# A change to a kernel

A Trainium2 kernel in raw Bass. Each change is traced through the code before it is run; then its result is given, and at the end why.

## The inputs

From the reference program:

~~~python
D_MODEL = 1024
BATCH = 1
SEQ = 512
DEPTH = 2
DEC_BATCH = 8
DEC_SEQ = 4
PAST_LEN = 4096
PAGE_SIZE = 128
N_EVEN = (DEPTH + 1) // 2
N_ODD = DEPTH // 2
N_VMIX = max(N_ODD - 1, 0)
MIX_A = D_MODEL // 2
H_A = 4
DV_A = MIX_A // H_A
DK_A = DV_A // 2
KA_DIM = H_A * DK_A
GK_RANK = 16
GK_NORM = 16.0
MIX_B = D_MODEL - MIX_A
H_B = 4
DV_B = MIX_B // H_B
N_B = 128
KB_DIM = H_B * N_B
SPLIT_SIZES = (KA_DIM, KA_DIM, MIX_A, MIX_A, GK_RANK, KB_DIM, KB_DIM, MIX_B, MIX_B)
IN_EVEN = sum(SPLIT_SIZES)
CHUNK = 64
LB_FLOOR = 1e-20
N_C = 64
H_C = D_MODEL // N_C
D_DECAY_LORA = 64
D_AAA_LORA = 64
D_MV_LORA = 32
D_GATE_LORA = 128
FFN_DIM = -(-8 * D_MODEL // (3 * 256)) * 256
PLE_DIM = 256
RMS_EPS = 1e-6
GN_EPS = 64e-5
kernel_name = 'gla_hgrn2_rwkv7_hybrid_step'
~~~

The reference program's inputs, by name, type and shape:

~~~text
x_prompt: float32 [1, 512, 1024]
x_sample: float32 [8, 4, 1024]
p_prompt: float32 [2, 1, 512, 256]
p_sample: float32 [2, 8, 4, 256]
state_gla: float32 [1, 8, 4, 64, 128]
state_hgrn: float32 [1, 8, 4, 128, 128]
state_rwkv: float32 [1, 8, 16, 64, 64]
state_shift: float32 [1, 8, 1024]
norm_mix: float32 [2, 1024]
norm_ffn: float32 [2, 1024]
norm_ple: float32 [2, 1024]
norm_final: float32 [1024]
w_in_even: float32 [1, 1024, 3600]
w_gk2: float32 [1, 16, 256]
b_gk: float32 [1, 256]
gla_norm: float32 [1, 128]
hgrn_gamma: float32 [1, 512]
hgrn_norm: float32 [1, 128]
w_out_even: float32 [1, 1024, 1024]
rw_mu: float32 [1, 6, 1024]
rw_wr: float32 [1, 1024, 1024]
rw_wk: float32 [1, 1024, 1024]
rw_wv: float32 [1, 1024, 1024]
rw_wo: float32 [1, 1024, 1024]
rw_w0: float32 [1, 1024]
rw_w1: float32 [1, 1024, 64]
rw_w2: float32 [1, 64, 1024]
rw_a0: float32 [1, 1024]
rw_a1: float32 [1, 1024, 64]
rw_a2: float32 [1, 64, 1024]
rw_v0: float32 [0, 1024]
rw_v1: float32 [0, 1024, 32]
rw_v2: float32 [0, 32, 1024]
rw_g1: float32 [1, 1024, 128]
rw_g2: float32 [1, 128, 1024]
rw_kk: float32 [1, 1024]
rw_ka: float32 [1, 1024]
rw_rk: float32 [1, 16, 64]
rw_lnw: float32 [1, 1024]
rw_lnb: float32 [1, 1024]
w_ffn_gate: float32 [2, 1024, 2816]
w_ffn_up: float32 [2, 1024, 2816]
w_ffn_down: float32 [2, 2816, 1024]
w_ple: float32 [2, 256, 1024]
w_ple_gate: float32 [2, 1024, 1024]
~~~

## The kernel

This version passes the check below. Parts that the changes do not touch are left out, as marked.

~~~python
from contextlib import ExitStack
import numpy as np
import concourse.bass as bass
from concourse import mybir
F32 = mybir.dt.float32
F32R = mybir.dt.float32r
ACT = mybir.ActivationFunctionType
ALU = mybir.AluOpType
ds = bass.ds
P = 128
D = 1024
KT = D // P
# ... lines 13 to 16 left out
TH = T // 2
FFN = 2816
FT = FFN // P // 2
PLE = 256
RMS_EPS = 1e-6
HA, DKA, HB, NBK, DV = 4, 64, 4, 128, 128
# ... lines 23 to 35 left out
    def done(self, step):
        self.n += 1
        assert (self.name, step) not in self.seen, (self.name, step)
        self.seen[self.name, step] = self.n
        return self.sem, 1
# ... lines 41 to 44 left out
    def at(self, step):
        if self.known is not None:
            return self.sem, self.known[self.name, step]
        return self.sem, 1
# ... lines 49 to 51 left out
VCOL = {}
# ... lines 53 to 99 left out
def trunk(nc, a, o, known, seen, stop=99):
    ctx = ExitStack()
    with ctx:
# ... lines 103 to 112 left out
        hT = sb("hT", [P, KT, T])
        xs_byte = (nc.sbuf_base + 31) // 32 * 32
        xs = sb("x_split", [P, 2 * KT * T], F32R)
        xh = xs[:, 0:KT * T].rearrange("p (k t) -> p k t", k=KT)
        xl = xs[:, KT * T:2 * KT * T].rearrange("p (k t) -> p k t", k=KT)
# ... lines 118 to 121 left out
        ones = sb("ones", [P, P])
        vec = sb("vectors", [P, 2, P])
        eps = sb("epsilons", [P, 3])
        eps_rms, eps_gn, bias17 = eps[:, 0:1], eps[:, 1:2], eps[:, 2:3]
# ... lines 126 to 129 left out
        ps = ctx.enter_context(nc.psum_tensor("ps", [P, 8, 512], F32))
        def col(name, i=0):
            half, at, _ = VCOL[name]
# ... lines 133 to 136 left out
        mm_ok = [sem("productA"), sem("productB")]
        bank_free = [sem("banksA_read"), sem("banksB_read")]
# ... lines 139 to 155 left out
        base = mix_byte
        hid = nc.alloc_sbuf_tensor_at("hidden_split", [P, 2, FT, T], F32R, offset=base)
        ple = nc.alloc_sbuf_tensor_at("ple_split", [P, 2, PLE // P, T], F32R, offset=base + 4 * 2 * FT * T)
        MIXF = 2 * FT * T + 2 * (PLE // P) * T
# ... lines 160 to 178 left out
        used = {}
# ... lines 180 to 185 left out
        def each(eng, n, name, body, first=0):
            if n - first > 2:
                with eng.Fori(first, n - 1) as i:
                    body(i, False)
            else:
                for i in range(first, n - 1):
                    body(i, False)
            if n > first:
                body(n - 1, True)
# ... lines 195 to 210 left out
        def act_head(act, name, s, i):
            use, kt = used[name][s] + i, stages[name][1][s][4]
            act.wait_ge(raw_in[s], 16 * use + 16)
            act.wait_ge(mm_ok[s], use)
            act.activation(wh[:, s, 0:kt * P], raw[:, s, 0:kt * P], ACT.Copy).then_inc(head_ok[s], 1)
        def dve_rest(dve, name, s, i):
            use, kt = used[name][s] + i, stages[name][1][s][4]
            dve.wait_ge(head_ok[s], use + 1)
            dve.tensor_tensor(wl[:, s, 0:kt * P], raw[:, s, 0:kt * P], wh[:, s, 0:kt * P].bitcast(F32),
                              ALU.subtract).then_inc(rest_ok[s], 1)
        def ahead(split, eng, name, s, i, last):
            if not last:
                split(eng, name, s, i + 1)
                return
            at = order.index(name) + 1
            while at < len(order) and len(stages[order[at]][1]) <= s:
                at += 1
            if at < len(order):
                split(eng, order[at], s, 0)
        def token_halves(name):
            return (slice(0, TP // 2), slice(TP // 2, T)) if name in ("rw_r", "rw_v") else (slice(0, TH), slice(TH, T))
        def unit_products(pe, name, i, s, ready=None, freed=False, between=None):
            _, _, _, _, kt, (uh, ul) = stages[name][1][s]
            use = used[name][s] + i
            pe.wait_ge(head_ok[s], use + 1)
            pe.wait_ge(rest_ok[s], use + 1)
            pe.wait_ge(bank_free[s], use)
            for k in range(kt):
                if ready is not None:
                    ready(pe, k)
                for w, x, first in ((wh, uh, True), (wh, ul, False), (wl, uh, False)):
                    for h, half in enumerate(token_halves(name)):
                        mm = pe.matmul(ps[:, 2 * s + h, 0:half.stop - half.start], w[:, s, k * P:(k + 1) * P],
                                       x[:, k, half], start=first and k == 0, stop=k == kt - 1 and w is wl)
                if freed and k < kt - 1:
                    mm.then_inc(x_free, 1)
# ... lines 247 to 253 stand in the diff
                    unit_products(pe, name, i, s, freed=freed and last and s == len(units) - 1)
# ... lines 255 to 261 stand in the diff
            return ps[:, 2 * s:2 * s + 2, 0:TH]
        def two(ap):
            return ap.rearrange("p (h t) -> p h t", h=2)
        def cols(at, *shape):
            n = int(np.prod(shape))
            ap = mix[:, at:at + n]
            if len(shape) == 2:
                return ap.rearrange("p (a b) -> p a b", a=shape[0])
            if len(shape) == 3:
                return ap.rearrange("p (a b c) -> p a b c", a=shape[0], b=shape[1])
            return ap
        xtok = cols(0, 5, D)
        vrow = cols(5 * D, 2, P)
# ... lines 275 to 279 left out
        vtok = cols(34 * T, 5, D)
        ktok = cols(0, 5, KTILES * P)
        soft = cols(34 * T + 5 * D, KTILES, T)
        pT = cols(34 * T + 5 * D + 5 * KTILES * P, 8, 5, CE)
# ... lines 284 to 288 left out
        vtok4 = cols(34 * T + 4 * D, 2, DV)
        ktok4 = cols(4 * KTILES * P, 2, P)
        lrT = cols(34 * T + 5 * D, T)
        wgk2 = cols(34 * T + 5 * D + 3300, HA * DKA)
        lbs = cols(34 * T + 5 * D + 5 * KTILES * P + 2500, 40)
        alias = nc.alloc_sbuf_tensor_at("even_scratch", [P, 8704], F32, offset=xs_byte)
        state = [alias[:, at:at + 768].rearrange("p (k v) -> p k v", k=KTILES) for at in (0, 7936, 4864)]
        sst = [alias[:, 768:1792], alias[:, 1792:2816]] + [cols(34 * T + 5 * D + i * NB * DV, NB * DV) for i in range(3)]
# ... lines 297 to 316 left out
        def act_embed(act):
# ... lines 318 to 320 left out
            act.dma_start(ones[:, :], a["ident"][:, P:2 * P]).then_inc(*E0.dma.loaded("o"))
            act.dma_start(tab[:, 0:7 * CE + T + NB + TS], a["even_tables"]).then_inc(*E0.dma.loaded("t"))
            for half, table in enumerate((VEC0, VEC1)):
                at = 0
                for name, n in table:
# ... lines 326 to 335 left out
                    act.dma_start(vrow[at:at + n, half, :], flat).then_inc(
# ... lines 337 to 366 left out
        sq_ok, sum_ok = sem("norm_square"), sem("norm_sum")
# ... lines 368 to 374 left out
        def clear_sum(dve, n):
            dve.memset(n.sum, 0.0).then_inc(sum_ok, 1)
        def square(act, n, s, t):
            act.wait_ge(sum_ok, t + n.sums)
            act.activation(n.sq[:, s, :], hT[:, ds(t, 1), :].rearrange("p one t -> p (one t)"),
                           ACT.Square).then_inc(sq_ok, 1)
        def add_squares(dve, n, s, t):
            dve.wait_ge(sq_ok, t + (n.squares + 1))
            dve.wait_ge(sum_ok, t + (n.sums + 1))
            dve.tensor_tensor(n.sum, n.sum, n.sq[:, s, :], ALU.add).then_inc(sum_ok, 1)
        def act_norm(act, n):
            s = n.s
            if n.number is None:
                act.wait_ge(*E0.dve.at("vec"))
                for k in range(KT):
                    if k >= 2:
                        act.wait_ge(*s.dve.at(f"sum{k - 2}"))
                    act.activation(n.sq[:, k % 2, :], hT[:, k, :], ACT.Square).then_inc(*s.act.done(f"sq{k}"))
            act.wait_ge(*s.pe.at("mean"))
            act.activation(two(n.rs), ps[:, 4:6, 0:TH], ACT.Ln, bias=eps_rms, scale=1.0 / D).then_inc(*s.act.done("ln"))
            act.wait_ge(*s.act.at("ln"))
            act.activation(n.rs, n.rs, ACT.Exp, scale=-0.5).then_inc(*s.act.done("rstd"))
            if n.out is None:
                for i in range(2):
                    act.wait_ge(mm_ok[i], used[n.before][i])
                for k in range(KT):
                    act.wait_ge(*(s.dve if k % 2 == 0 else s.pool).at(f"y{k}"))
                    act.activation(xh[:, k, :], n.y[:, k % 3, :], ACT.Copy, scale=n.gain(k)).then_inc(*s.act.done(f"h{k}"))
        def scaled(eng, signal, n, k):
# ... lines 404 to 407 left out
            if k >= 3:
                eng.wait_ge(*n.s.dve.at(f"l{k - 3}"))
            eng.tensor_tensor(n.y[:, k % 3, :], hT[:, k, :], n.rs, ALU.mult).then_inc(*signal.done(f"y{k}"))
        def dve_norm(dve, n):
            s = n.s
            for k in range(KT if n.number is None else 0):
                dve.wait_ge(*s.act.at(f"sq{k}"))
                if k == 0:
                    dve.tensor_copy(n.sum, n.sq[:, 0, :]).then_inc(*s.dve.done("sum0"))
                else:
                    dve.wait_ge(*s.dve.at(f"sum{k - 1}"))
                    dve.tensor_tensor(n.sum, n.sum, n.sq[:, k % 2, :], ALU.add).then_inc(*s.dve.done(f"sum{k}"))
            dve.wait_ge(*s.act.at("rstd"))
            if n.out is not None:
# ... lines 422 to 426 left out
            for k in range(KT):
                dve.wait_ge(*s.act.at(f"h{k}"))
                dve.scalar_tensor_tensor(out=xl[:, k, :], in0=n.y[:, k % 3, :], scalar=n.gain(k),
                                         in1=xh[:, k, :].bitcast(F32), op0=ALU.mult, op1=ALU.subtract).then_inc(
# ... lines 431 to 434 left out
        def pool_norm(pool, n):
            if n.out is None:
                pool.wait_ge(*n.s.act.at("rstd"))
                for k in range(1, KT, 2):
                    scaled(pool, n.s.pool, n, k)
        def pe_norm(pe, n):
            s = n.s
            if n.number is None:
                pe.wait_ge(*s.dve.at(f"sum{KT - 1}"))
            else:
                pe.wait_ge(sum_ok, n.sums + 9)
            for h in range(2):
                mm = pe.matmul(ps[:, 4 + h, 0:TH], ones[:, :], n.sum[:, h * TH:(h + 1) * TH], start=True, stop=True)
            mm.then_inc(*s.pe.done("mean"))
        def tile_ready(n):
            def ready(pe, k):
                pe.wait_ge(*n.s.dve.at(f"l{k}"))
            return ready
# ... lines 453 to 458 stand in the diff
        E3 = Section("even_scores")
        E4 = Section("even_chunks")
        E5 = Section("even_gate")
        K40 = float(2.0 ** 40)
        even_units = [(name, i, s, i == stages[name][0] - 1) for name in
                      ("f_b", "gk", "k_a", "q_a", "q_b", "v_a", "i_b", "g_a", "g_b")
                      for i in range(stages[name][0]) for s in range(len(stages[name][1]))]
        value_tile = {u: u - 13 for u in range(13, 21)}
        job_after = {13: 0, 14: 1, 17: 2, 18: 3, 20: 4, 22: 5, 24: 6, 26: 7}
        steps_after = {10: 2, 11: 2, 12: 2, 15: 3, 16: 3, 18: 1, 19: 5, 20: 1, 21: 5, 22: 1, 23: 5, 24: 1, 25: 5}
        def row_group(h):
            return 32 * (0, 2, 1, 3, 0, 1, 2, 3)[h]
        def pe_even_in(pe):
            for u, (name, i, s, last) in enumerate(even_units):
                between = (lambda: value_rows(pe, u - 1)) if u - 1 in value_tile else None
                unit_products(pe, name, i, s, tile_ready(norm0) if u == 0 else None, between=between)
                if u == 5:
                    pe.wait_ge(bank_free[0], used["k_a"][0])
                    pe.wait_ge(*E1.dma.at("wgk2"))
                    for k in range(2):
                        for h in range(2):
                            mm = pe.matmul(ps[:, 4 + 2 * k + h, 0:TH], wgk2[0:16, k * P:(k + 1) * P],
                                           lrT[0:16, h * TH:(h + 1) * TH], start=True, stop=True)
# ... lines 482 to 493 left out
        def act_even_in(act):
            act.dma_start(wgk2[0:16, :], a["w_gk2"][0]).then_inc(*E1.dma.loaded("wgk2"))
            decay, exps = act_decay(act), act_scores(act)
            for u, (name, i, s, last) in enumerate(even_units):
                act.wait_ge(mm_ok[s], used[name][s] + i + 1)
                if name == "gk":
                    act.activation(two(lrT)[0:16], out2(s)[0:16], ACT.Copy).then_inc(bank_free[s], 1)
                elif name == "q_b":
                    act.activation(two(qq[:, 2 + 2 * i + s, :]), out2(s), ACT.Copy).then_inc(bank_free[s], 1)
                elif u in value_tile:
                    t = value_tile[u]
                    act.activation(two(vT[:, t, :]), out2(s), ACT.Copy).then_inc(*E1.act.done(f"v{t}"))
                elif name in ("g_a", "g_b"):
                    t = 2 * i + s + (4 if name == "g_b" else 0)
                    act.activation(two(gate[:, t, :]), out2(s), ACT.Copy).then_inc(bank_free[s], 1)
# ... lines 509 to 511 left out
                if u in value_tile:
# ... lines 513 to 515 left out
                    act.activation(vtok4[row_group(t):row_group(t) + TS, t // 4, :], ps[0:TS, 2 * s + 1, 0:P],
                                   ACT.Copy).then_inc(bank_free[s], 1)
# ... lines 518 to 522 left out
        def dve_even_in(dve):
            decay, factor = dve_decay(dve), dve_factors(dve)
            for u, (name, i, s, last) in enumerate(even_units):
                if name in ("f_b", "k_a", "q_a"):
                    dve.wait_ge(mm_ok[s], used[name][s] + i + 1)
                if name == "f_b":
                    dve.tensor_copy(two(lg[:, 2 + 2 * i + s, :]), out2(s)).then_inc(bank_free[s], 1)
                if name == "k_a":
                    dve.tensor_copy(two(kk[:, s, :]), out2(s)).then_inc(bank_free[s], 1)
                if name == "q_a":
                    dve.tensor_scalar(two(qq[:, s, :]), out2(s), DKA ** -0.5, None, ALU.mult).then_inc(bank_free[s], 1)
# ... lines 534 to 554 left out
        def dve_decay(dve):
# ... lines 556 to 567 left out
            for s in range(2):
                dve.wait_ge(bank_free[s], used["k_a"][s])
# ... lines 570 to 572 left out
            dve.wait_ge(*E2.act.at("ln"))
# ... lines 574 to 586 left out
            for t in range(4):
                dve.tensor_scalar(soft[:, 2 + t, :], lg[:, 2 + t, :], lb_c[:, t:t + 1], None, ALU.subtract).then_inc(
# ... lines 589 to 615 left out
        def act_decay(act):
            act.wait_ge(*E2.dve.at("g0"))
            act.activation(lb_e, lb_t, ACT.Exp).then_inc(*E2.act.done("ge"))
# ... lines 619 to 621 left out
            act.activation(lb_1m, lb_om, ACT.Ln).then_inc(*E2.act.done("l1m"))
            yield
            act.wait_ge(*E2.dve.at("abs"))
            act.activation(soft, soft, ACT.Exp, scale=-1.0).then_inc(*E2.act.done("e"))
            yield
            act.wait_ge(*E2.act.at("e"))
            act.activation(soft, soft, ACT.Ln, bias=1.0).then_inc(*E2.act.done("ln"))
            yield
            act.wait_ge(*E2.dve.at("kz"))
            act.activation(kk[:, 2:6, :], kk[:, 2:6, :], ACT.Exp).then_inc(*E2.act.done("kb"))
            yield
            act.wait_ge(*E2.dve.at("abs2"))
            act.activation(soft[:, 2:6, :], soft[:, 2:6, :], ACT.Exp, scale=-1.0).then_inc(*E2.act.done("e2"))
            yield
            act.wait_ge(*E2.act.at("e2"))
            act.activation(soft[:, 2:6, :], soft[:, 2:6, :], ACT.Ln, bias=1.0).then_inc(*E2.act.done("ln2"))
            yield
            for s in range(2):
                act.wait_ge(bank_free[s], used["v_a"][s])
            act.activation(qq[:, 2:6, :], qq[:, 2:6, :], ACT.Silu).then_inc(*E2.act.done("qs"))
# ... lines 642 to 648 left out
        def pool_scores(pool):
            for n, (kt, level) in enumerate(steps):
# ... lines 651 to 658 left out
                pool.tensor_tensor(e[:, :, 1, :], b[:, :, 1, :], mid, ALU.subtract).then_inc(*E3.pool.done(f"e{n}"))
# ... lines 660 to 670 left out
        def dve_factors(dve):
            for s in range(2):
                dve.wait_ge(bank_free[s], used["q_b"][s])
# ... lines 674 to 764 left out
        gla_out, hgrn_out, out_sem = sem("gla_sample_out"), sem("hgrn_sample_out"), sem("outputs_out")
# ... lines 766 to 892 left out
        def pe_norm_sums(pe, first):
            pe.wait_ge(*E5.act.at(f"sq{first}"))
            for h in range(first, first + 4):
                if h >= 2:
                    pe.wait_ge(*E5.act.at(f"m{h - 2}"))
                pe.matmul(ps[:, 3 + 4 * (h % 2), 0:TP], ones[:, :], factor[:, h, :], start=True, stop=True).then_inc(
                    *E5.pe.done(f"m{h}"))
        def act_chunks(act):
# ... lines 901 to 910 left out
            for s in range(2):
                act.wait_ge(bank_free[s], used["w_out"][s])
            act.activation(gate, gate, ACT.Silu).then_inc(*E4.act.done("gate"))
            for c in range(NCE):
                act.wait_ge(*E4.pe.at(f"o{c}"))
                act.activation(oT[:, :, c * CE:(c + 1) * CE], ps[:, o_bank(c), :].rearrange("p (h t) -> p h t", h=8),
                               ACT.Copy).then_inc(*E4.act.done(f"o{c}"))
                if c == 3:
                    act.wait_ge(*E4.pe.at(f"si{KTILES - 1}"))
                    for i in range(2):
                        act.activation(iv[i], ps[:, 4 * i, :], ACT.Copy).then_inc(*E4.act.done(f"iv{i}"))
                if c == 5:
# ... lines 923 to 925 left out
                    act.activation(oT[:, :, TP:T], out, ACT.Copy).then_inc(*E4.act.done("os"))
# ... lines 927 to 938 left out
            act.activation(rstd_s, ps[:, 0, 8 * TS:16 * TS].rearrange("p (h t) -> p h t", h=8), ACT.Ln, bias=eps_rms,
                           scale=1.0 / DV).then_inc(*E5.act.done("ms"))
            for first in (0, 4):
                for h in range(first, first + 4):
                    act.wait_ge(*E5.pe.at(f"m{h}"))
                    act.activation(factor[:, h, :], ps[:, 3 + 4 * (h % 2), 0:TP], ACT.Ln, bias=eps_rms,
                                   scale=1.0 / DV).then_inc(*E5.act.done(f"m{h}"))
                if first == 0:
                    act.wait_ge(*E5.act.at("ms"))
                    act.activation(rstd_s, rstd_s, ACT.Exp, scale=-0.5).then_inc(*E5.act.done("rs"))
                act.wait_ge(*E5.act.at(f"m{first + 3}"))
                act.activation(factor[:, first:first + 4, :], factor[:, first:first + 4, :], ACT.Exp, scale=-0.5).then_inc(
# ... lines 951 to 983 left out
        def dve_normed(dve, h):
            gain = col("gla_norm") if h < HA else col("hgrn_norm")
# ... lines 986 to 992 left out
        def dve_normed_samples(dve):
            dve.wait_ge(*E4.act.at("os"))
            dve.wait_ge(*E5.act.at("rs"))
# ... lines 996 to 1001 left out
        def pool_chunks(pool):
            pool.wait_ge(mm_ok[0], used["w_out"][0])
            pool.wait_ge(mm_ok[1], used["w_out"][1])
# ... lines 1005 to 1029 left out
            for kt in range(KTILES):
                pool.wait_ge(*E4.dve.at(f"ss{kt}"))
                for r0, nr, dst in sample_state_out(kt):
                    pool.dma_start(dst, sst[kt][r0:r0 + nr, :, :]).then_inc(gla_out if kt < 2 else hgrn_out, 16)
# ... lines 1034 to 1037 left out
        def act_gate(act):
            act.wait_ge(gla_out, 16 * 4)
            act.wait_ge(prompt_out, 16 * KTILES)
            act.wait_ge(*E4.pe.at(f"kv{KTILES - 1}_1"))
            act.wait_ge(*E5.dve.at("ys"))
            for h in range(8):
                act.wait_ge(*E5.dve.at(f"y{h}"))
                act.activation(xh[:, h, :], oT[:, h, :], ACT.Copy).then_inc(*E5.act.done(f"h{h}"))
        def dve_gate(dve):
            dve.wait_ge(gla_out, 16 * 4)
            dve.wait_ge(prompt_out, 16 * KTILES)
            for h in range(8):
                dve.wait_ge(*E5.act.at(f"h{h}"))
                dve.tensor_tensor(xl[:, h, :], oT[:, h, :], xh[:, h, :].bitcast(F32), ALU.subtract).then_inc(
# ... lines 1052 to 1058 stand in the diff
            def act_part(act):
# ... lines 1060 to 1070 stand in the diff
                def body(i, last):
                    for s in range(2):
# ... lines 1073 to 1089 stand in the diff
        ptok = cols(MIXF, 5, PLE)
        pf = cols(MIXF + 5 * PLE, PLE // P, T)
        act_out = cols(MIXF + 5 * PLE + 2 * T, T)
        sig_out = cols(26048, 2, T)
        prod = cols(MIXF + 5 * PLE + 3 * T, T)
        norm_o = Norm("mix1", lambda k: col("norm_mix", 8 + k), "rw_r", 2, out=cols(21760, KT, T))
        norm_f1 = Norm("ffn1", lambda k: col("norm_ffn", 8 + k), "up10", 3, at=21760)
        yT = cols(4 * T, KT, T)
        ytok = cols(12 * T, 5, D)
        norm_y = Norm("final", lambda k: col("norm_final", k), "final", 5, out=yT)
        def first_counts(dve):
            for s in (sum_ok, prod_ok, hrest_ok, hhead_ok, added_ok):
                dve.sem_inc(s, 1)
        def tail_of(i):
            S = Section(f"ple_in{i}")
            last = [(bank_free[s], used[f"up{i}0"][s]) for s in range(2)]
            norm_f = norm_f0 if i == 0 else norm_f1
            norm_p = Norm(f"ple{i}", lambda k: col("norm_ple", 8 * i + k), f"ple{i}", 3 * i + 1)
            norm_n = norm_o if i == 0 else norm_y
            def act_in(act):
# ... lines 1110 to 1127 left out
            def dve_in(dve):
# ... lines 1129 to 1136 left out
                dve.tensor_tensor(ple[:, 1, :, :], pf, ple[:, 0, :, :].bitcast(F32), ALU.subtract).then_inc(
                    *S.dve.done("rest"))
                dve.wait_ge(*S.act.at("wh"))
                dve.tensor_tensor(plew[:, 1, :, :], plew_raw[:, :, :], plew[:, 0, :, :].bitcast(F32), ALU.subtract).then_inc(
                    *S.dve.done("wl"))
            def act_split(act):
                act.wait_ge(*S.dve.at("t4"))
                act.activation(ple[:, 0, :, :], pf, ACT.Copy).then_inc(*S.act.done("head"))
                act.wait_ge(*S.dma.at("p"))
                act.activation(plew[:, 0, :, :], plew_raw[:, :, :], ACT.Copy).then_inc(*S.act.done("wh"))
            def up(half):
# ... lines 1148 to 1177 stand in the diff
                    each(dve, FT, name, body)
                return dict(tensor=pe_part, scalar=act_part, vector=dve_part)
            def down(half):
                def hidden(pe, k):
                    pe.wait_ge(hrest_ok, FT * (2 * i + half) + k + 2)
                pe_part, act_part, dve_part = add_stage(f"down{i}{half}", hidden, norm_p if half else None)
                return dict(tensor=pe_part, scalar=act_part, vector=dve_part)
            name = f"ple{i}"
            G = Section(f"ple_out{i}")
# ... lines 1187 to 1193 stand in the diff
                        pe.wait_ge(*G.dve.at(f"g{j - 2}"))
                    for k in range(PLE // P):
                        for w, x in ((0, 0), (0, 1), (1, 0)):
                            for h in range(2):
                                mm = pe.matmul(ps[:, 4 + 2 * s + h, 0:TH], plew[:, w, k, j * P:(j + 1) * P],
                                               ple[:, x, k, h * TH:(h + 1) * TH], start=k == 0 and w == 0 and x == 0,
                                               stop=k == 1 and w == 1)
                    mm.then_inc(*G.pe.done(f"p{j}"))
            def act_ple(act):
# ... lines 1203 to 1223 stand in the diff
                                      ALU.mult).then_inc(*G.dve.done(f"g{j}"))
# ... lines 1225 to 1233 stand in the diff
                n = P if tt < 4 else TS
                act.wait_ge(*F.pe.at(f"t{j}"))
                act.activation(ytok[0:n, tt, half * 512:half * 512 + 512], ps[0:n, 4 + j % 4, :], ACT.Copy).then_inc(
                    *F.act.done(f"t{j}"))
        def pe_final(pe):
            pe.wait_ge(*norm_y.s.act.at("ln"))
            for j, (tt, half) in enumerate((t, k) for t in range(5) for k in range(2)):
                n = P if tt < 4 else TS
                if j >= 4:
                    pe.wait_ge(*F.act.at(f"t{j - 4}"))
                if j < 2:
                    pe.wait_ge(*norm_y.s.dve.at(f"y{4 * half + 3}"))
                for k in range(4):
                    mm = pe.transpose(ps[0:n, 4 + j % 4, k * P:(k + 1) * P], yT[:, 4 * half + k, tt * P:tt * P + n],
                                      ident[:, :])
                mm.then_inc(*F.pe.done(f"t{j}"))
        def pool_final(pool):
# ... lines 1251 to 1258 left out
            pool.wait_ge(hgrn_out, 16 * 4)
# ... lines 1260 to 1302 left out
        def act_mix(act):
            act.wait_ge(added_ok, 9)
            for i in range(2):
                act.wait_ge(mm_ok[i], used["rw_r"][i])
# ... lines 1307 to 1311 left out
        def act_mix2(act):
            act.wait_ge(*O0.pe.at(f"mix{KT - 1}"))
            act.activation(lw_.rearrange("p (h t) -> p h t", h=2), ps[0:64, 4:6, 0:TH], ACT.Tanh).then_inc(
                *O0.act.done("lw"))
            act.wait_ge(*O0.pe.at(f"mix{2 * KT - 1}"))
            act.activation(la_.rearrange("p (h t) -> p h t", h=2), ps[0:64, 6:8, 0:TH], ACT.Copy).then_inc(
                *O0.act.done("la"))
            for i in range(KT):
# ... lines 1320 to 1323 left out
                act.activation(two((t1, t2)[i % 2]), ps[:, b0:b0 + 2, 0:TH], ACT.Sigmoid, bias=col("rw_w0", i)).then_inc(
                    *O0.act.done(f"w{i}"))
                act.wait_ge(*O0.pe.at(f"a2{i}"))
                act.activation(two((e1, e2)[i % 2]), ps[:, 4 + b0:6 + b0, 0:TH], ACT.Sigmoid, bias=col("rw_a0", i)).then_inc(
# ... lines 1328 to 1368 left out
        def pe_mix(pe):
            pe.wait_ge(*O0.dma.at("all"))
            pe.wait_ge(*norm_o.s.act.at("ln"))
# ... lines 1372 to 1379 left out
            for s in range(2):
                pe.wait_ge(bank_free[s], used["rw_r"][s])
# ... lines 1382 to 1412 left out
        def dve_x(dve, name):
            for k in range(3):
                mixed(dve, name, k)
            for k in range(KT):
                dve.wait_ge(*O1.act.at(f"{name}h{k}"))
                dve.tensor_tensor(two(xl[:, k, :]), ymixes[k % 3], two(xh[:, k, :].bitcast(F32)),
                                  ALU.subtract).then_inc(*O1.dve.done(f"{name}l{k}"))
                if k + 3 < KT:
                    mixed(dve, name, k + 3)
        def act_x(act, name):
# ... lines 1423 to 1427 left out
            for k in range(KT):
                if at > 0 and k < KT - 1:
                    act.wait_ge(x_free, (KT - 1) * (at - 1) + k + 1)
                elif at > 0:
                    for s in range(2):
                        act.wait_ge(mm_ok[s], used[name][s])
                act.wait_ge(*O1.dve.at(f"{name}y{k}"))
                act.activation(two(xh[:, k, :]), ymixes[k % 3], ACT.Copy).then_inc(*O1.act.done(f"{name}h{k}"))
        def x_ready(name):
            def ready(pe, k):
# ... lines 1438 to 1442 left out
        def plain(eng_split, name):
            def run(eng):
                for i, s, t, last in units_of(name):
                    eng.wait_ge(mm_ok[s], used[name][s] + i + 1)
                    ahead(eng_split, eng, name, s, i, last)
            return run
        def dve_r(dve):
            for i, s, t, last in units_of("rw_r"):
                if t == KT - 1:
                    dve_x(dve, "rw_k")
                dve.wait_ge(mm_ok[s], used["rw_r"][s] + i + 1)
                ahead(dve_rest, dve, "rw_r", s, i, last)
        def act_r(act):
            for i, s, t, last in units_of("rw_r"):
                if t == KT - 1:
                    act_x(act, "rw_k")
                act.wait_ge(mm_ok[s], used["rw_r"][s] + i + 1)
# ... lines 1460 to 1462 left out
                act.activation(r[:, NCO - 1, :], ps[:, 2 * s + 1, TP // 2:T - TP // 2], ACT.Copy).then_inc(bank_free[s], 1)
        def act_k(act):
            for i, s, t, last in units_of("rw_k"):
                if t == KT - 1:
                    act_x(act, "rw_g1")
                act.wait_ge(mm_ok[s], used["rw_k"][s] + i + 1)
# ... lines 1469 to 1474 left out
                act.activation(two(e1), out2(s), ACT.Square, scale=col("rw_kk", t)).then_inc(*O1.act.done(f"sq{t}"))
                if t > 0:
                    act.wait_ge(*O1.dve.at(f"end{t - 1}"))
                act.activation(two(t1), out2(s), ACT.Copy, scale=col("rw_kk", t)).then_inc(*O1.act.done(f"k{t}"))
                act.activation(e2, qrF[:, t, 1, :], ACT.Exp, scale=-1.0).then_inc(*O1.act.done(f"e2{t}"))
                act.activation(qrF[:, t, 1, :], qrF[:, t, 1, :], ACT.Exp)
                act.activation(qrF[:, t, 0, :], qrF[:, t, 0, :], ACT.Exp).then_inc(*O1.act.done(f"e{t}"))
                act.wait_ge(*O1.dve.at(f"be{t}"))
                act.activation(keys_of(t)[:, :, 0, :], chunked(t2), ACT.Copy).then_inc(*O1.act.done(f"k0{t}"))
        def act_v(act):
            for i, s, t, last in units_of("rw_v"):
                act.wait_ge(mm_ok[s], used["rw_v"][s] + i + 1)
# ... lines 1487 to 1883 left out
        def act_chunks_odd(act, q, preparation):
            vu = vus[q % 2]
            for j in chunks_of(q):
# ... lines 1887 to 1892 left out
                act.activation(vu[32:64, j, :, :, :].rearrange("p i g v -> p g i v"),
                               ps[32:64, 3:5, 0:256].rearrange("p g (i v) -> p g i v", i=4), ACT.Copy,
                               scale=-1.0).then_inc(*O2.act.done(f"U{n}"))
# ... lines 1896 to 1899 left out
                act.activation(qrF[:, :, 0, CO * n:CO * n + CO].rearrange("p (i b) t -> p b i t", b=2), out_sum,
                               ACT.Copy).then_inc(*O2.act.done(f"o{n}"))
# ... lines 1902 to 1972 left out
        def act_state_rows(act, b):
# ... lines 1974 to 1978 left out
            act.activation(lio[64 * (b % 2):64 * (b % 2) + 64, :].rearrange("p (h k) -> p h k", h=2), ps[0:64, 6:8, :],
                           ACT.Copy).then_inc(*O2.act.done(f"so{b}"))
# ... lines 1981 to 2022 left out
        def pe_variance(pe, q):
            i = late_tiles[q]
            pe.wait_ge(*O3.act.at(f"sq{i}"))
            if q >= 2:
                pe.wait_ge(*O3.act.at(f"ln{late_tiles[q - 2]}"))
# ... lines 2028 to 2053 left out
        def act_late(act):
# ... lines 2055 to 2059 left out
            act.activation(gate_w[0][:, :], g2, ACT.Copy).then_inc(*O3.act.done("heads"))
            for q in range(KT + 3):
# ... lines 2062 to 2065 left out
                if q == 6:
                    act.wait_ge(*O3.act.at("ln3"))
                    act.activation(factors_of(KT), factors_of(KT), ACT.Exp, scale=-0.5)
                    act.activation(qrF[:, 0:4, 1, 0:TP], qrF[:, 0:4, 1, 0:TP], ACT.Exp, scale=-0.5).then_inc(
                        *O3.act.done("rs0"))
            act.wait_ge(*O3.act.at(f"ln{KT - 1}"))
            act.activation(qrF[:, 4:8, 1, 0:TP], qrF[:, 4:8, 1, 0:TP], ACT.Exp, scale=-0.5).then_inc(*O3.act.done("rs4"))
            act.wait_ge(*O2.pe.at("ns3"))
            for i in range(KT):
                act.wait_ge(*O3.dve.at(f"y{i}"))
                act.activation(xh[:, i, :], qrF[:, i, 0, :], ACT.Copy).then_inc(*O3.act.done(f"h{i}"))
# ... lines 2077 to 2081 left out
        def act_log(act, i):
            act.wait_ge(*O3.pe.at(f"var{i}"))
            act.activation(factors_of(i), late_bank(2, i), ACT.Ln, bias=eps_gn, scale=1.0 / NC).then_inc(
                *O3.act.done(f"ln{i}"))
        def dve_late(dve):
            for q in range(KT + 2):
                if q <= KT:
                    i = late_tiles[q]
                    x = values_of(i)
                    dve.wait_ge(*O3.pe.at(f"mean{i}"))
                    dve.scalar_tensor_tensor(out=x, in0=late_bank(0, i), scalar=-1.0 / NC, in1=x, op0=ALU.mult,
                                             op1=ALU.add).then_inc(*O3.dve.done(f"xc{i}"))
                if q == 1:
# ... lines 2095 to 2097 left out
                    dve.tensor_tensor(gate_w[1][:, :], g2, gate_w[0].bitcast(F32)[:, :], ALU.subtract).then_inc(
# ... lines 2099 to 2105 left out
            for i in range(KT):
                x = values_of(i)
                by_pairs = x.rearrange("p (k t) -> p k t", k=KT)
                dve.wait_ge(*O3.act.at(f"rs{i // 4 * 4}"))
# ... lines 2110 to 2137 left out
        def late_rest(dve, k):
            dve.wait_ge(*O3.act.at(f"h{k}"))
            dve.tensor_tensor(xl[:, k, :], qrF[:, k, 0, :], xh[:, k, :].bitcast(F32), ALU.subtract).then_inc(
# ... lines 2141 to 2143 left out
                pe_gate_factor(pe, k + 2)
            if k in (2, 4, 6):
                pe_state_rows(pe, k // 2 - 1)
            pe.wait_ge(*O3.dve.at(f"l{k}"))
        def pe_rw_o(pe):
            for u in range(KT):
                between = (lambda: pe_state_rows(pe, u + 2)) if 1 <= u < KT - 1 else None
                unit_products(pe, "rw_o", u // 2, u % 2, o_ready if u == 0 else None, between=between)
        def act_rw_o(act):
            for u in range(KT):
                i, s = u // 2, u % 2
# ... lines 2155 to 2163 stand in the diff
                i, s = u // 2, u % 2
# ... lines 2165 to 2172 stand in the diff
        odd_late = [dict(gpsimd=pool_states)]
        def all_quads(eng, prepare, chunks):
            go_on(prepare(eng, 0), len(parts_of(0)))
            for q in range(QUADS + 1):
                preparation = prepare(eng, q + 1) if q < QUADS else iter(())
                chunks(eng, q, preparation)
                go_on(preparation, len(parts_of(QUADS - 1)))
        def pe_chunks_odd(pe, q, preparation):
            for j in chunks_of(q):
                pe_chunk(pe, q, j, preparation)
        odd_late += [dict(tensor=lambda e: all_quads(e, pe_prepare, pe_chunks_odd),
                          scalar=lambda e: all_quads(e, act_prepare, act_chunks_odd),
# ... lines 2185 to 2191 stand in the diff
        todo = [
            dict(sync=lambda e: [sp_stage(e, n) for n in order[:order.index("rw_r")]]),
            dict(vector=first_counts),
            dict(tensor=pe_embed, scalar=act_embed, vector=dve_embed),
            dict(scalar=lambda e: [act_head(e, "f_b", s, 0) for s in range(2)],
                 vector=lambda e: [dve_rest(e, "f_b", s, 0) for s in range(2)]),
            norm_part(norm0),
            dict(tensor=pe_even_in, scalar=act_even_in, vector=dve_even_in, gpsimd=pool_scores),
# ... lines 2200 to 2206 stand in the diff
            dict(sync=lambda e: [sp_stage(e, n) for n in order[order.index("rw_o") + 1:]]),
        ] + tail_parts[1] + [
            norm_part(norm_y), dict(tensor=pe_final, scalar=act_final, gpsimd=pool_final),
        ]
        todo = todo[:stop]
        with nc.Block() as block:
            @block.sync
            def _(sp):
                for part in todo:
                    if "sync" in part:
# ... lines 2217 to 2242 left out
_OUTS = [("y_prompt", (1, TP, D)), ("y_sample", (NB, ST, D)), ("gla_prompt", (1, 1, HA, DKA, DV)),
# ... lines 2244 to 2267 left out
~~~

## The check

Each version is built for the chip and then run in the instruction-level simulator with its race detector on. The run must end, and the outputs must be finite and agree with the reference within bounds. A version can fail by a data race, a semaphore race, a deadlock, NaN or inf, wrong values, a read of memory that it has not written, or a refusal by the build. The simulator fills memory that was never written with NaN and refuses most reads of bytes that still belong to an earlier tile.

## Change 1, to the kernel above

~~~diff
--- before.py
+++ after.py
@@ -247,7 +247,7 @@
                 if between is not None and k == kt // 2:
                     between()
             mm.then_inc(mm_ok[s], 1)
-        def pe_stage(pe, name, ready=None, freed=False):
+        def pe_stage(pe, name, ready=None, freed=False, between=None):
             n, units = stages[name]
             def products(i, last):
                 for s in range(len(units)):
@@ -255,7 +255,8 @@
             first = 0
             if ready is not None:
                 for s in range(len(units)):
-                    unit_products(pe, name, 0, s, ready if s == 0 else None, freed and n == 1)
+                    unit_products(pe, name, 0, s, ready if s == 0 else None, freed and n == 1,
+                                  between if s == 0 else None)
                 first = 1
             each(pe, n, name, products, first)
         def out2(s):
@@ -453,6 +454,41 @@
         def norm_part(n):
             return dict(tensor=lambda e: pe_norm(e, n), scalar=lambda e: act_norm(e, n),
                         vector=lambda e: dve_norm(e, n), gpsimd=lambda e: pool_norm(e, n))
+        def unscaled_head(act, n, k):
+            act.activation(xh[:, k, :], hT[:, k, :], ACT.Copy, scale=n.gain(k)).then_inc(*n.s.act.done(f"h{k}"))
+        def unscaled_rest(dve, n, k):
+            dve.wait_ge(*n.s.act.at(f"h{k}"))
+            dve.scalar_tensor_tensor(out=xl[:, k, :], in0=hT[:, k, :], scalar=n.gain(k), in1=xh[:, k, :].bitcast(F32),
+                                     op0=ALU.mult, op1=ALU.subtract).then_inc(*n.s.dve.done(f"l{k}"))
+        def pe_mean(pe, n):
+            pe.wait_ge(sum_ok, n.sums + 9)
+            for h in range(2):
+                mm = pe.matmul(ps[:, 6 + h, 0:TH], ones[:, :], n.sum[:, h * TH:(h + 1) * TH], start=True, stop=True)
+            mm.then_inc(*n.s.pe.done("mean"))
+        def act_rstd(act, n):
+            act.wait_ge(*n.s.pe.at("mean"))
+            act.activation(two(n.rs), ps[:, 6:8, 0:TH], ACT.Ln, bias=eps_rms, scale=1.0 / D).then_inc(*n.s.act.done("ln"))
+            act.wait_ge(*n.s.act.at("ln"))
+            act.activation(n.rs, n.rs, ACT.Exp, scale=-0.5).then_inc(*n.s.act.done("rstd"))
+        def act_unscaled(act, n, name):
+            act.wait_ge(mm_ok[0], used[name][0] + 4)
+            act.wait_ge(mm_ok[1], used[name][1] + 4)
+            for k in range(KT):
+                if k == KT - 1:
+                    act.wait_ge(bank_free[1], used[name][1] + 4)
+                unscaled_head(act, n, k)
+                if k == 1:
+                    act.wait_ge(bank_free[1], used[name][1] + 4)
+                    square(act, n, 1, KT - 1)
+                if k == 3:
+                    ahead(act_head, act, name, 1, 3, True)
+        def dve_unscaled(dve, n, name):
+            for k in range(KT):
+                unscaled_rest(dve, n, k)
+                if k == 1:
+                    add_squares(dve, n, 1, KT - 1)
+                if k == 3:
+                    ahead(dve_rest, dve, name, 1, 3, True)
         norm0 = Norm("mix0", lambda k: col("norm_mix", k), "f_b")
         E1 = Section("even_in")
         E2 = Section("even_decay")
@@ -1052,7 +1088,7 @@
                     *E5.dve.done(f"l{h}"))
             for kt in range(2, KTILES):
                 new_sample_state(dve, kt, 1)
-        def add_stage(name, ready, norm=None):
+        def add_stage(name, ready, norm=None, shared=False):
             n, units = stages[name]
             def pe_part(pe):
                 pe_stage(pe, name, ready)
@@ -1060,11 +1096,22 @@
                 def body(i, last):
                     for s in range(2):
                         act.wait_ge(mm_ok[s], used[name][s] + i + 1)
+                        if norm is not None and shared and last and s == 1:
+                            continue
                         ahead(act_head, act, name, s, i, last)
                         if norm is not None:
                             act.wait_ge(bank_free[s], used[name][s] + i + 1)
+                            if not shared:
+                                unscaled_head(act, norm, 2 * i + s)
                             square(act, norm, s, 2 * i + s)
-                each(act, n, name, body)
+                if norm is None:
+                    each(act, n, name, body)
+                else:
+                    for i in range(n):
+                        body(i, i == n - 1)
+                    if shared:
+                        act_unscaled(act, norm, name)
+                    act_rstd(act, norm)
             def dve_part(dve):
                 if norm is not None:
                     clear_sum(dve, norm)
@@ -1073,17 +1120,27 @@
                         dve.wait_ge(mm_ok[s], used[name][s] + i + 1)
                         h = hT[:, ds(2 * i + s, 1), :].rearrange("p one (h t) -> p (one h) t", h=2)
                         dve.tensor_tensor(h, h, out2(s), ALU.add).then_inc(bank_free[s], 1)
+                        if norm is not None and shared and last and s == 1:
+                            continue
                         ahead(dve_rest, dve, name, s, i, last)
                         if norm is not None:
+                            if not shared:
+                                unscaled_rest(dve, norm, 2 * i + s)
                             add_squares(dve, norm, s, 2 * i + s)
-                each(dve, n, name, body)
+                if norm is None:
+                    each(dve, n, name, body)
+                else:
+                    for i in range(n):
+                        body(i, i == n - 1)
+                    if shared:
+                        dve_unscaled(dve, norm, name)
             return pe_part, act_part, dve_part
         def gate_ready(pe, k):
             pe.wait_ge(*E5.dve.at(f"l{k}"))
         norm_f0 = Norm("ffn0", lambda k: col("norm_ffn", k), "up00", 0)
-        out_even = add_stage("w_out", gate_ready, norm_f0)
-        def act_hgrn_out(act):
-            act.wait_ge(hgrn_out, 16 * 4)
+        out_even = add_stage("w_out", gate_ready, norm_f0, True)
+        def hgrn_states_out(eng):
+            eng.wait_ge(hgrn_out, 16 * 4)
         silu_ok, prod_ok = sem("ffn_silu"), sem("ffn_product")
         hhead_ok, hrest_ok = sem("hidden_head"), sem("hidden_rest")
         added_ok = sem("ple_added")
@@ -1148,30 +1205,36 @@
                 name = f"up{i}{half}"
                 base = FT * (2 * i + half) + 1
                 def pe_part(pe):
-                    pe_stage(pe, name, tile_ready(norm_f) if half == 0 else None)
+                    if half == 0:
+                        pe_stage(pe, name, tile_ready(norm_f), between=lambda: pe_mean(pe, norm_f))
+                    else:
+                        pe_stage(pe, name)
                 def act_part(act):
                     def body(j, last):
                         act.wait_ge(mm_ok[0], used[name][0] + j + 1)
                         ahead(act_head, act, name, 0, j, last)
-                        act.wait_ge(prod_ok, base + j)
-                        act.activation(two(act_out), out2(0), ACT.Silu).then_inc(bank_free[0], 1)
                         act.wait_ge(bank_free[0], used[name][0] + j + 1)
-                        act.sem_inc(silu_ok, 1)
+                        act.activation(act_out, act_out, ACT.Silu).then_inc(silu_ok, 1)
                         act.wait_ge(mm_ok[1], used[name][1] + j + 1)
                         ahead(act_head, act, name, 1, j, last)
                         act.wait_ge(prod_ok, base + j + 1)
                         act.activation(hid[:, 0, ds(j, 1), :], prod.unsqueeze(1), ACT.Copy).then_inc(hhead_ok, 1)
                     each(act, FT, name, body)
                 def dve_part(dve):
+                    if half == 0:
+                        dve.wait_ge(*norm_f.s.act.at("rstd"))
                     def body(j, last):
+                        dve.wait_ge(mm_ok[0], used[name][0] + j + 1)
+                        dve.wait_ge(prod_ok, base + j)
+                        dve.tensor_tensor(two(act_out), two(norm_f.rs), out2(0), ALU.mult).then_inc(bank_free[0], 1)
                         ahead(dve_rest, dve, name, 0, j, last)
-                        dve.wait_ge(bank_free[0], used[name][0] + j + 1)
                         dve.wait_ge(mm_ok[1], used[name][1] + j + 1)
                         dve.wait_ge(hrest_ok, base + j)
-                        dve.tensor_tensor(two(prod), two(act_out), out2(1), ALU.mult).then_inc(prod_ok, 1)
-                        dve.wait_ge(prod_ok, base + j + 1)
-                        dve.sem_inc(bank_free[1], 1)
+                        dve.tensor_tensor(two(prod), two(norm_f.rs), out2(1), ALU.mult).then_inc(bank_free[1], 1)
                         ahead(dve_rest, dve, name, 1, j, last)
+                        dve.wait_ge(bank_free[1], used[name][1] + j + 1)
+                        dve.wait_ge(silu_ok, base + j)
+                        dve.tensor_tensor(prod, prod, act_out, ALU.mult).then_inc(prod_ok, 1)
                         dve.wait_ge(hhead_ok, base + j + 1)
                         dve.tensor_tensor(hid[:, 1, ds(j, 1), :], prod.unsqueeze(1),
                                           hid[:, 0, ds(j, 1), :].bitcast(F32), ALU.subtract).then_inc(hrest_ok, 1)
@@ -1187,7 +1250,8 @@
             tiles = [(j, j // 2, j % 2) for j in range(8)]
             def pe_ple(pe):
                 for j, it, s in tiles:
-                    unit_products(pe, name, it, s, tile_ready(norm_p) if j == 0 else None)
+                    unit_products(pe, name, it, s, tile_ready(norm_p) if j == 0 else None,
+                                  between=(lambda: pe_mean(pe, norm_p)) if j == 0 else None)
                     if j == 0:
                         pe.wait_ge(*S.dve.at("wl"))
                     if j >= 2:
@@ -1203,21 +1267,25 @@
                 for j, it, s in tiles:
                     act.wait_ge(mm_ok[s], used[name][s] + it + 1)
                     ahead(act_head, act, name, s, it, it == 3)
-                    if j >= 2:
-                        act.wait_ge(*G.dve.at(f"g{j - 2}"))
-                    act.activation(two(sig_out[:, s, :]), out2(s), ACT.Sigmoid).then_inc(bank_free[s], 1)
+                    act.wait_ge(bank_free[s], used[name][s] + it + 1)
+                    act.activation(sig_out[:, s, :], sig_out[:, s, :], ACT.Sigmoid).then_inc(*G.act.done(f"s{j}"))
                     if j >= 1:
                         act.wait_ge(added_ok, 8 * i + j + 1)
                         square(act, norm_n, 1 - s, j - 1)
                 act.wait_ge(added_ok, 8 * i + 9)
                 square(act, norm_n, 1, 7)
             def dve_ple(dve):
+                dve.wait_ge(*norm_p.s.act.at("rstd"))
                 clear_sum(dve, norm_n)
                 for j, it, s in tiles:
+                    dve.wait_ge(mm_ok[s], used[name][s] + it + 1)
+                    if j >= 2:
+                        dve.wait_ge(*G.dve.at(f"g{j - 2}"))
+                    dve.tensor_tensor(two(sig_out[:, s, :]), two(norm_p.rs), out2(s), ALU.mult).then_inc(bank_free[s], 1)
                     ahead(dve_rest, dve, name, s, it, it == 3)
                     if j >= 1:
                         add_squares(dve, norm_n, 1 - s, j - 1)
-                    dve.wait_ge(bank_free[s], used[name][s] + it + 1)
+                    dve.wait_ge(*G.act.at(f"s{j}"))
                     dve.wait_ge(*G.pe.at(f"p{j}"))
                     dve.wait_ge(added_ok, 8 * i + 1 + j)
                     dve.tensor_tensor(two(prod), two(sig_out[:, s, :]), ps[:, 4 + 2 * s:6 + 2 * s, 0:TH],
@@ -1225,9 +1293,9 @@
                     dve.wait_ge(*G.dve.at(f"g{j}"))
                     dve.tensor_tensor(hT[:, j, :], hT[:, j, :], prod, ALU.add).then_inc(added_ok, 1)
                 add_squares(dve, norm_n, 1, 7)
-            return [norm_part(norm_f), dict(scalar=act_in), up(0), down(0),
+            return [dict(scalar=act_in), up(0), down(0),
                     dict(tensor=pe_in, scalar=act_split, vector=dve_in), up(1), down(1),
-                    norm_part(norm_p), dict(tensor=pe_ple, scalar=act_ple, vector=dve_ple)]
+                    dict(tensor=pe_ple, scalar=act_ple, vector=dve_ple)]
         F = Section("final")
         def act_final(act):
             for j, (tt, half) in enumerate((t, k) for t in range(5) for k in range(2)):
@@ -2155,9 +2223,13 @@
                 if 1 <= u < KT - 1:
                     act_state_rows(act, u + 2)
                 act.wait_ge(mm_ok[s], used["rw_o"][s] + i + 1)
+                if u == KT - 1:
+                    break
                 ahead(act_head, act, "rw_o", s, i, u >= KT - 2)
                 act.wait_ge(bank_free[s], used["rw_o"][s] + i + 1)
                 square(act, norm_f1, s, u)
+            act_unscaled(act, norm_f1, "rw_o")
+            act_rstd(act, norm_f1)
         def dve_rw_o(dve):
             clear_sum(dve, norm_f1)
             for u in range(KT):
@@ -2165,8 +2237,11 @@
                 dve.wait_ge(mm_ok[s], used["rw_o"][s] + i + 1)
                 h = two(hT[:, u, :])
                 dve.tensor_tensor(h, h, out2(s), ALU.add).then_inc(bank_free[s], 1)
+                if u == KT - 1:
+                    break
                 ahead(dve_rest, dve, "rw_o", s, i, u >= KT - 2)
                 add_squares(dve, norm_f1, s, u)
+            dve_unscaled(dve, norm_f1, "rw_o")
         def states_out(eng):
             eng.wait_ge(slot_out[0], 16 * (NB // 2 + 1))
             eng.wait_ge(slot_out[1], 16 * (NB // 2))
@@ -2185,7 +2260,7 @@
                           vector=lambda e: all_quads(e, dve_prepare, dve_chunks_odd))]
         odd_late += [
             dict(tensor=pe_late, scalar=act_late, vector=dve_late, gpsimd=pool_out),
-            dict(tensor=pe_rw_o, scalar=lambda e: (act_rw_o(e), states_out(e)), vector=dve_rw_o),
+            dict(tensor=pe_rw_o, scalar=lambda e: (act_rw_o(e), states_out(e)), vector=lambda e: (dve_rw_o(e), states_out(e))),
         ]
         OUTS = 2 + 5
         tail_parts = [tail_of(0), tail_of(1)]
@@ -2200,7 +2275,7 @@
             dict(tensor=pe_chunks, scalar=act_chunks, vector=dve_chunks, gpsimd=pool_chunks),
             dict(scalar=act_gate, vector=dve_gate),
             dict(tensor=out_even[0], scalar=out_even[1], vector=out_even[2]),
-            dict(scalar=act_hgrn_out),
+            dict(scalar=hgrn_states_out, vector=hgrn_states_out),
         ] + tail_parts[0] + [
             dict(sync=lambda e: [sp_stage(e, n) for n in order[order.index("rw_r"):order.index("rw_o") + 1]]),
         ] + odd_parts + odd_late + [
~~~

### Trace

1. The diff, hunk by hunk.
 - `pe_stage` takes `between` and passes it to unit s=0 of trip 0, which calls it at `k == kt // 2`.
 - New helpers: `unscaled_head`/`unscaled_rest` split hT·gain into xh/xl without rstd. `pe_mean` writes ps banks 6 and 7. `act_rstd` reads them into `n.rs`. `act_unscaled`/`dve_unscaled` run all eight tiles at the end of a shared stage.
 - `add_stage` gains `shared`; with a norm its loops are unrolled. w_out is shared, and down{i}1 is not.
 - `hgrn_states_out` now also runs on vector.
 - `up`: vector multiplies by `norm_f.rs` into act_out and prod, and Silu runs in place.
 - `ple`: vector multiplies by `norm_p.rs` into sig_out, and Sigmoid runs in place with a new `s{j}`.
 - `norm_part(norm_f)` and `norm_part(norm_p)` leave the tail.
 - `act_rw_o`/`dve_rw_o` break at u=7 into the unscaled helpers; vector also runs `states_out`.

2. Algebra. rstd depends on the token only, so (h·g·rstd)W = rstd·((h·g)W). In `up` both factors are scaled: act_out = rs·P0, then Silu, and prod = rs·P1·silu. In `ple` sig_out = rs·P, then Sigmoid. The values agree with the old form.

3. Banks of `pe_mean`. Unit s writes banks 2s and 2s+1, so the stage uses 0–3. `pe_mean` uses 6 and 7, while the old mean used 4 and 5. Who reads 6/7 earlier? For up00, among the earlier users are the w_out stage's predecessors: `act_chunks` reads `o_bank(c)`, and pe_norm_sums uses 3 and 7 (`3 + 4*(h%2)`). Those reads finish before `E5.act` "m" feeds y and l, on which w_out's `gate_ready` waits, so TensorE has passed them. `iv` reads 0 and 4. For norm_f1, `act_state_rows` reads `ps[0:64, 6:8, :]` during rw_o, at b=u+2 up to 8 for u=6. TensorE's pe_mean waits `sum_ok`, n.sums+9, that is, the add for tile 7. Its square is issued by scalar inside `act_unscaled`, after the u=6 state-row copy in scalar's queue. ScalarE is strict FIFO, so the copy is ahead, and `square` waits on semaphores that come later. The copy has also been issued several instructions earlier, and its output "so8" may be waited on further by states_out. The skill's page says FIFO for engine queues; the collision on banks 6/7 needs the copy unfinished when a later activation has completed and signalled, which in-order execution rules out for completion. The race detector, though, counts semaphores: a square incremented on the same queue after the copy is an in-order successor.

4. For norm_p, the banks are 6/7 in the ple stage. The ple side product (`p{j}`) uses 4+2s..6+2s, that is 6/7 for odd j. `pe_mean` is called within unit j=0; `p1` comes after unit j=1, and writes banks 6,7 at TensorE. The reader of 6,7 is `act_rstd`'s Ln. What orders p1 after that Ln? The waits before p1 are `if j >= 2` g{j-2} only, so j=1 has none, except unit_products for j=1 (head_ok, rest_ok, bank_free[1] at `use`).

5. Do those transitively cover Ln? Unit j=1 is trip it=0 of s=1; it waits head_ok[1], rest_ok[1] and bank_free[1] at the values reached in the prior stage, down{i}1. `act_rstd` sits at the end of down{i}1's act_part, after all heads, and its Ln needs pe_mean, so it follows head and rest for ple's first units. Hence nothing in unit j=1 waits for Ln. The remaining waits are unit j=0's: `tile_ready(norm_p)` waits l0..l7, none tied to rstd. After unit 0 comes `pe.wait_ge(*S.dve.at("wl"))`, which is earlier still.

6. Check `p0`: it writes banks 4 and 5, not read by the Ln. `p1` does matmuls into 6 and 7 with start=True. Between pe_mean's increment at k=4 of unit 0 and p1 stand the rest of unit 0 (k=4..7, 24 matmuls), p0 (12 matmuls), and unit 1 (48 matmuls). In time the Ln is likely over, yet order needs a semaphore. Does unit 1 have a hidden wait? Lines 1187–1193 of `pe_ple` are printed in the diff: unit_products, `if j == 0: wl`, `if j >= 2: g{j-2}`. No Ln wait is among them.

7. Is a wait reachable through `head_ok` of unit 1? In down{i}1, `ahead(act_head, ..., s, i, last)` for last trip, s=1 issues head of ple unit (0,s=1). Its activation precedes the rstd in scalar's queue. `ahead` in act_ple at j=0 issues unit (1,0), used by j=2. So unit 1 rests on pre-Ln instructions. Likewise `bank_free[1]` at used["ple"][1] is raised by the last residual add of down. That confirms no link.

8. In the earlier form the mean was in banks 4/5 and `p0` wrote 4/5, but pe_norm ran before xl existed: l0 waited y0, y0 waited rstd, so unit 0's `ready` covered the Ln. The change drops that chain, since unscaled l{k} need no rstd. Could the race show for up? There pe_mean's banks 6/7 are next written by `pe_in` (its lines are left out) or by the ple stage, and up's units wait bank_free raised by vector after `rstd`; that closes.

9. So the Ln read of 6/7 against p1's write is unordered, for both i=0 and i=1, in every run of the detector. Is unit 1's order perhaps carried by DVE? `dve_ple` starts with rstd wait, raising bank_free[0] for j=0; TensorE waits that only at unit j=2, after p1.

10. Other places. `n.rs`/`n.sum` storage for the norms is on left-out lines. xh/xl overwritten in down{i}1 while up weights: down reads hid, not xh, and mm_ok of up{i}1 is waited before, so the units of up are finished. act_out: vector writes trip j after `prod_ok` base+j, the last reader being the product of j-1; closed. prod's first write in a trip is after `hrest_ok`, and its second is after `bank_free[1]`; closed. Silu after bank_free[0], `silu_ok` base+j: the first count would be base = 1 for j=0, requiring silu_ok ≥ 1; one increment per trip gives j+1, and base+j = j+1. `first_counts` does not raise silu_ok; closed.

11. act_unscaled: at k=1 `square` for tile 7 waits bank_free[1] at +4, raised by vector's add before `dve_unscaled`; vector's rest k waits h{k}. No cycle: heads 0 and 1 need only products. In w_out, xh is overwritten after both mm_ok reach +4; xl follows h, so closed.

12. Weighing: the fault is p1's matmul into banks 6/7 against scalar's Ln reading them, with no semaphore between, certain to be unordered whatever the timing. The value and deadlock checks close. A detector that tracks happens-before should report a data race in the first ple stage.

Verdict before the run: it fails with a data race (chance of passing: 22 in 100).

### Result

The version failed with a data race.

~~~text
PsumBankConflict: PSUM bank conflict (core 0): PE WRITE(ps) and the earlier Activation READ(ps) both use PSUM bank 6, partitions 0-31, and nothing orders them: the earlier instruction is Activation instruction #373 and engine PE is only synchronized with Activation instructions through #372.
Prior Instruction I-14690 : ACT Activation wait:S[norm_ple0_pe]>=1 out=[dt.float32@mix_set+29472:[[30016, 128], [1, 544]]] in=[dt.float32@ps_set+3072:[[4096, 128], [512, 2], [1, 272]], dt.float32@epsilons_set:[[3, 128], [1, 1]], 0.0009765625, 0] func=ActivationFunctionType.Ln  update:S[norm_ple0_act]++1
Current Instruction I-4969 :  PE Matmult out=[dt.float32@ps_set+3072:[[4096, 128], [1, 272]]] in=[dt.float32r@ple_split_50_set:[[2176, 128], [1, 272]], dt.float32r@ple_weight_split_51_set+128:[[4096, 128], [1, 128]]] start_tensor_calc=True stop_tensor_calc=False tile_size=(128, 128) tile_position=(0, 0) 
~~~

## Trying a fix

Step 12, built on steps 4 to 8, found this fault: Activation #373 is the Ln of `act_rstd` for `norm_ple0`, reading banks 6 and 7; the Matmult is `p1`, and PE is synchronized only through #372. It needs a wait on `ln` before `p1`.

~~~diff
--- before.py
+++ after.py
@@ -1253,4 +1253,6 @@
                     unit_products(pe, name, it, s, tile_ready(norm_p) if j == 0 else None,
                                   between=(lambda: pe_mean(pe, norm_p)) if j == 0 else None)
+                    if j == 1:
+                        pe.wait_ge(*norm_p.s.act.at("ln"))
                     if j == 0:
                         pe.wait_ge(*S.dve.at("wl"))
~~~

The wait puts the Ln before `p1` in both tails. It cannot close a cycle: `mean` is raised inside unit 0, and the Ln needs nothing later from TensorE. In `up`, `bank_free` raised after `rstd` already covers banks 6 and 7. The open risk is a hidden second fault: `n.rs` now lives through both `up` halves, and its storage and that of the PLE weights stand on left-out lines. Chance of passing: 76 in 100.

The patched version passed the check.

The run confirms that the race was the only fault the check had to report: both tails now pass. The patch cures the fault with one wait on the Ln before `p1`, and it gives up only the freedom of `p1` and later TensorE work to run ahead of that Ln. No printed line shows another place to mend. The patched version was not run on a chip.

## Why change 1 failed

The rule is the check's, and the Trainium skill's PSUM page agrees: a TensorE write and a ScalarE read of one bank and quadrant must be ordered, since at once they raise `PSUM_COLLISION`.

Before the change `l0` waited on rstd, so `tile_ready` ordered all later TensorE work after the Ln. Whether a chip would meet the race is unclear: many matmuls separate mean and `p1`, but nothing guarantees that the Ln ends within them.

The trace in hindsight. The forecast was right. Steps 4 to 9 decided it, and step 9 rightly ruled out the vector route. Step 6 miscounts: "the rest of unit 0 (k=4..7, 24 matmuls)". `between()` stands after trip k=4's matmuls, so k=5 to 7 remain, 3·3·2 = 18, taking kt as 8. The 12 of `p0` and the 48 of unit 1 recount correctly. Step 7 rests partly on the left-out `order`. The result settles the doubt whether a hidden wait covers the Ln for i=0; the message names only `norm_ple0`, so it does not show i=1. The patched version passed, so the value and deadlock closures of steps 2, 10 and 11 stand in the simulator.

To carry over. When a change removes the data dependency that made later work wait for a PSUM reader, whether or not the read moves to other banks, find the next access by another engine to the banks and quadrants it reads, and name the chain of waits that puts that access after the reader has completed.
